# A change to a kernel

A Trainium2 kernel in Tile. Each change is traced through the code before it is run; then its result is given, and at the end why.

## The inputs

From the reference program:

~~~python
D_MODEL = 2048
BATCH = 1
SEQ = 512
DEPTH = 1
DEC_BATCH = 8
DEC_SEQ = 4
PAST_LEN = 4096
PAGE_SIZE = 128
MIX_WIDTH = D_MODEL
ATTN_WIDTH = MIX_WIDTH // 2
POOL_WIDTH = MIX_WIDTH - ATTN_WIDTH
HEAD_DIM = 64
N_HEADS_A = ATTN_WIDTH // HEAD_DIM
DILATED_CONFIGS = ((128, 1), (512, 4), (2048, 16))
MAX_WINDOW = max(w for w, _ in DILATED_CONFIGS)
BLOCK = 128
POOL_WINDOWS = (2, 4, 8, 16)
N_POOL_GROUPS = len(POOL_WINDOWS)
POOL_GROUP_DIM = POOL_WIDTH // N_POOL_GROUPS
POOL_STATE = max(POOL_WINDOWS) - 1
NUM_BUCKETS = 32
MAX_DISTANCE = MAX_WINDOW
D_FF = -(-8 * D_MODEL // (3 * 256)) * 256
IN_COLS = 3 * ATTN_WIDTH + POOL_WIDTH
EPS = 1e-6
kernel_name = "hymba_dilated_pool_decoder_step"
_drawn_inputs = setup_inputs
def setup_inputs(seed: int = 0) -> dict:
    key = jax.random.key(seed)
    ks = jax.random.split(key, 16)
    win_cache = min(MAX_WINDOW, PAST_LEN)
    nrm = jax.random.normal
    f32 = jnp.float32
    return {
        "x_prompt": nrm(ks[0], (BATCH, SEQ, D_MODEL), f32),
        "x_sample": nrm(ks[1], (DEC_BATCH, DEC_SEQ, D_MODEL), f32),
        "cache_k": nrm(ks[2], (DEPTH, DEC_BATCH, win_cache, N_HEADS_A, HEAD_DIM), f32),
        "cache_v": nrm(ks[3], (DEPTH, DEC_BATCH, win_cache, N_HEADS_A, HEAD_DIM), f32),
        "state_pool": nrm(ks[4], (DEPTH, DEC_BATCH, POOL_STATE, POOL_WIDTH), f32),
        "rel_bias": 0.5 * nrm(ks[5], (NUM_BUCKETS, N_HEADS_A), f32),
        "norm_mix": 1.0 + 0.05 * nrm(ks[6], (DEPTH, D_MODEL), f32),
        "w_in": nrm(ks[7], (DEPTH, D_MODEL, IN_COLS), f32) * D_MODEL ** -0.5,
        "w_pool": nrm(ks[8], (DEPTH, N_POOL_GROUPS, POOL_GROUP_DIM, POOL_GROUP_DIM), f32) * POOL_GROUP_DIM ** -0.5,
        "pool_scale": 1.0 + 0.05 * nrm(ks[9], (DEPTH, POOL_WIDTH), f32),
        "w_out": nrm(ks[10], (DEPTH, MIX_WIDTH, D_MODEL), f32) * MIX_WIDTH ** -0.5,
        "norm_ffn": 1.0 + 0.05 * nrm(ks[11], (DEPTH, D_MODEL), f32),
        "w_gate": nrm(ks[12], (DEPTH, D_MODEL, D_FF), f32) * D_MODEL ** -0.5,
        "w_up": nrm(ks[13], (DEPTH, D_MODEL, D_FF), f32) * D_MODEL ** -0.5,
        "w_down": nrm(ks[14], (DEPTH, D_FF, D_MODEL), f32) * D_FF ** -0.5,
        "norm_final": 1.0 + 0.05 * nrm(ks[15], (D_MODEL,), f32),
    }
def setup_inputs(seed=0):
    import zlib
    import numpy as np
    out = dict(_drawn_inputs(seed))
    spreads = {}
    factors = {}
    for name, (base, spread) in spreads.items():
        noise = np.random.default_rng([zlib.crc32(name.encode()), seed]).standard_normal(out[name].shape)
        drawn = base * np.exp(spread * noise) if base else spread * noise
        out[name] = __import__('jax').numpy.asarray(drawn.astype(out[name].dtype))
    for name, factor in factors.items():
        out[name] = (out[name] * factor).astype(out[name].dtype)
    return out
~~~

## The kernel

This version passes the check below. Parts that the changes do not touch are left out, as marked.

~~~python
import math
from collections import deque
from contextlib import ExitStack
import numpy as np
import concourse.bass as bass
import concourse.tile as tile
from concourse import mybir
F32 = mybir.dt.float32
F32R = mybir.dt.float32r
AF = mybir.ActivationFunctionType
ALU = mybir.AluOpType
AX = mybir.AxisListType
PSUM = bass.MemoryType.PSUM
DRAM = bass.MemoryType.DRAM
P = 128
DM = 2048
KT = DM // P
SEQ = 512
DB, DT = 8, 4
NS = DB * DT
TOK = SEQ + NS
HALF = TOK // 2
H, DH = 16, 64
FF = 5632
NFF = FF // P
NB = 32
WC = 2048
EPS = 1e-6
NEG = -1.0e30
CONFIGS = ((128, 1), (512, 4), (2048, 16))
POOL_W = (2, 4, 8, 16)
PST = 15
KEYS = [i for i in range(WC - 512) if i % 16 < DT] + list(range(WC - 512, WC))
NK = len(KEYS)
NJ = NK // P
NL = NK + NS
HL = NL // 2
NK1 = HL - NS
PIECE = 2048
U_ORDER = [6, 7, 4, 5, 2, 3, 0, 1]
CHUNK = 11
def bucket(d):
    if d < NB // 2:
        return max(d, 0)
    v = np.log(np.float32(d) / np.float32(NB // 2)) / np.float32(math.log(WC / (NB // 2))) * np.float32(NB // 2)
    return min(NB // 2 + int(v), NB - 1)
def mult(d):
    return sum(1 for w, s in CONFIGS if 0 <= d <= w and d % s == 0)
def split12(x):
    m, e = np.frexp(np.float64(x))
    hi = np.ldexp(np.round(m * 4096) / 4096, e)
    return np.float32(hi), np.float32(np.float64(x) - hi)
def constants():
    c = {}
# ... lines 55 to 87 left out
    c["sel"] = sel
    c["delta"] = (r[:, None] // NB == np.arange(DT)[None]).astype(np.float32)
    vm = (rb[:, None, None] % 4 == np.arange(4)[None, :, None]) & (rl[:, None, None] == np.arange(P)[None, None] // 64)
    c["vmask"] = vm.astype(np.float32)
    c["sel64"] = ((rh * 32 + rb * 4 + rt)[:, None] == np.arange(64)[None]).astype(np.float32)
    c["rcnt"] = np.ascontiguousarray(np.broadcast_to(1.0 / np.arange(1, 17, dtype=np.float32), (P, 16)))
    c["ident"] = np.eye(P, dtype=np.float32)
    return c
class Stream:
    def __init__(self, nc, pool, units, width, ahead_dma, ahead_prep, held):
        self.nc, self.pool, self.units, self.width = nc, pool, units, width
        self.ahead_dma, self.ahead_prep, self.held = ahead_dma, ahead_prep, held
        self.nd = self.np = self.nu = 0
        self.raw, self.parts = {}, {}
    def load(self, upto):
        while self.nd < min(len(self.units), upto):
            ap = self.units[self.nd]
            t = self.pool.tile([P, self.width, P], F32, tag="raw", name="raw", bufs=self.ahead_dma)
            self.nc.sync.dma_start(t[:, :ap.shape[1]], ap)
            self.raw[self.nd] = (t, ap.shape[1])
            self.nd += 1
    def prep(self, upto):
        nc = self.nc
        bufs = self.ahead_prep + self.held
        while self.np < min(len(self.units), upto):
            self.load(self.np + 1)
            t, n = self.raw.pop(self.np)
            hi = self.pool.tile([P, self.width, P], F32R, tag="whi", name="whi", bufs=bufs)
            lo = self.pool.tile([P, self.width, P], F32R, tag="wlo", name="wlo", bufs=bufs)
            nc.scalar.activation(hi[:, :n], t[:, :n], AF.Copy)
            nc.vector.tensor_sub(lo[:, :n], t[:, :n], hi[:, :n].bitcast(F32))
            self.parts[self.np] = (hi, lo, n)
            self.np += 1
    def next(self):
        self.prep(self.nu + 1 + self.ahead_prep)
        self.load(self.np + self.ahead_dma)
        r = self.parts.pop(self.nu)
        self.nu += 1
        return r
def program(ctx, tc, a):
    nc = tc.nc
    ctx.enter_context(tc.manual_schedule())
    def pool(name, side="left", **k):
        return tc.tile_pool(name=name, bufs=1, side=side, **k)
    cst = ctx.enter_context(pool("cst"))
    dr = ctx.enter_context(tc.tile_pool(name="dr", bufs=1, space=DRAM))
    pacc = ctx.enter_context(tc.tile_pool(name="pacc", bufs=1, space=PSUM))
    dma = nc.sync.dma_start
    gains = cst.tile([P, 3, KT], F32, name="gains")
    nc.scalar.dma_start(gains, a["gains"])
    ones = cst.tile([P, P], F32, name="ones")
    nc.gpsimd.memset(ones, 1.0 / DM)
    fd = dr.tile([H, P, 640], F32, name="fd")
    mixd = [dr.tile([P, TOK], F32, name=f"mixd{i}") for i in range(KT)]
    x1d = [dr.tile([P, TOK], F32, name=f"x1d{i}") for i in range(KT)]
    def two(t):
        return t.rearrange("p (a b) -> p a b", a=2)
    def acc_tile():
        return pacc.tile([P, 2, 512], F32, tag="acc", name="acc", bufs=2)
    def mm3(acc, wh, wl, xh, xl, i, kt, start, stop):
        for h in range(2):
            c = slice(h * HALF, (h + 1) * HALF)
            o = acc[:, h, :HALF]
            nc.tensor.matmul(o, wh[:, i, :], xh[:, kt, c], start=start, stop=False)
            nc.tensor.matmul(o, wh[:, i, :], xl[:, kt, c], start=False, stop=False)
            nc.tensor.matmul(o, wl[:, i, :], xh[:, kt, c], start=False, stop=stop)
    def inv_rms(pool, ssum, banks, out):
        v = pool.tile([P, TOK], F32, name="rv", tag="rv")
        s = pool.tile([P, TOK], F32, name="rs", tag="rs")
        for h in range(2):
            c = slice(h * HALF, (h + 1) * HALF)
            nc.tensor.matmul(banks[h][:, :HALF], ones, ssum[:, c], start=True, stop=True)
            nc.vector.tensor_scalar(v[:, c], banks[h][:, :HALF], EPS, None, op0=ALU.add)
        nc.scalar.activation(s, v, AF.Sqrt)
        nc.vector.reciprocal(out, s)
# ... lines 163 to 166 left out
    UW = 4
    NU = KT // UW
# ... lines 169 to 172 left out
    order += [24 + ft for ft in u_order]
    col = lambda w, nt, u: w[nt][:, UW * u:UW * u + UW, :]
    units = []
    for u in range(NU):
        units += [col(a["w_in"], nt, u) for nt in order[:2]]
    for nt in order[2:]:
        units += [col(a["w_in"], nt, u) for u in range(NU)]
    for i in range(KT // 2):
        for nt in (i, i + KT // 2):
            units += [col(a["w_out"], nt, u) for u in range(NU)]
    chunks = [(c, min(CHUNK, NFF - c)) for c in range(0, NFF, CHUNK)]
    pa = ExitStack()
    wpa = ctx.enter_context(pool("wpa"))
    ws = Stream(nc, wpa, units, UW, 4, 3, 2)
    hp_ = pa.enter_context(pool("hp"))
    hH = hp_.tile([P, KT, TOK], F32R, name="hH")
    hL = hp_.tile([P, KT, TOK], F32R, name="hL")
    rinv = hp_.tile([P, TOK], F32, name="rinv")
    ep = pa.enter_context(pool("ep"))
    psx = ExitStack()
    pS = psx.enter_context(tc.tile_pool(name="pS", bufs=1, space=PSUM))
    accq, acck = acc_tile(), acc_tile()
    with pool("st", side="right") as sp:
        rb33 = sp.tile([NB + 1, H], F32, name="rb33")
        nc.gpsimd.memset(rb33, 1.0)
        nc.scalar.dma_start(rb33[:NB], a["rel_bias"])
        c33 = sp.tile([NB + 1, 640], F32, name="c33")
        nc.scalar.dma_start(c33, a["c33"])
        f_sb = ep.tile([H, 640], F32, name="f_sb", tag="pm")
        fps = pS.tile([P, 2, 512], F32, tag="samp", name="fps")
        for i in range(2):
            nc.tensor.matmul(fps[:H, i, :320], rb33, c33[:, 320 * i:320 * i + 320], start=True, stop=True)
        ssum = sp.tile([P, TOK], F32, name="ssum")
        xts = [None] * KT
        def load_x(lo, hi):
            for kt in range(lo, hi):
                xts[kt] = sp.tile([P, TOK], F32, name="xt", tag="xt", bufs=KT)
                dma(xts[kt], a["xT"][kt])
        def norm_step(kt):
            x = xts[kt]
            gcol = gains[:, 0, kt:kt + 1]
            nc.scalar.activation(hH[:, kt, :], x, AF.Copy, scale=gcol)
            nc.vector.scalar_tensor_tensor(hL[:, kt, :], x, gcol, hH[:, kt, :].bitcast(F32), op0=ALU.mult,
                                           op1=ALU.subtract)
        def square_step(kt):
            if kt == 0:
                nc.scalar.activation(ssum, xts[kt], AF.Square)
            else:
                sq = sp.tile([P, TOK], F32, name="sq", tag="sq", bufs=2)
                nc.scalar.activation(sq, xts[kt], AF.Square)
                nc.vector.tensor_add(ssum, ssum, sq)
        load_x(0, 1)
        ws.load(2)
        load_x(1, 4)
        ws.load(4)
        load_x(4, 8)
        ws.load(5)
        load_x(8, KT)
        nc.vector.tensor_copy(f_sb.rearrange("p (a b) -> p a b", a=2), fps[:H, :, :320])
        norm_step(0)
        ws.prep(2)
        norm_step(1)
        for u in range(NU):
            wq, wk = ws.next(), ws.next()
            for i in range(UW):
                kt = UW * u + i
                if kt + 2 < KT:
                    norm_step(kt + 2)
                square_step(kt)
                for acc, w in ((accq, wq), (acck, wk)):
                    mm3(acc, w[0], w[1], hH, hL, i, kt, kt == 0, kt == KT - 1)
        dma(fd, f_sb[:, None, :].to_broadcast([H, P, 640]))
        inv_rms(sp, ssum, [pS.tile([P, 512], F32, tag=t, name="racc") for t in "ST"], rinv)
    ra = ExitStack()
    at = ra.enter_context(pool("at", side="right"))
    pieces = []
    for g in range(4):
        for kh in range(2):
            for bl in range(4):
                pieces.append((a["ck0"] if kh == 0 else a["ck1"])[g, bl])
        for j in range(NJ):
            pieces.append(a["cv"][g, j])
    NBUF = 3
    loaded = deque()
    state = {"n": 0}
    ident = at.tile([P, P], F32, name="ident")
    rb4 = at.tile([P, H], F32, name="rb4")
    delta = at.tile([P, DT], F32, name="delta")
    bohR = at.tile([P, NL], F32R, name="bohR")
    browR = at.tile([16, NL], F32R, name="browR")
    selR = at.tile([16, P], F32R, name="selR")
    vmask = at.tile([P, 4, P], F32, name="vmask")
    sel64 = at.tile([P, 64], F32, name="sel64")
    btH = at.tile([P, 4, P], F32R, name="btH")
    btL = at.tile([P, 4, P], F32R, name="btL")
    qz = [at.tile([P, 2, 160], F32, name=f"qz{i}") for i in range(4)]
    qd = [at.tile([P, 2, 32], F32, name=f"qd{i}") for i in range(4)]
    kn = [at.tile([P, NS], F32, name=f"kn{i}") for i in range(4)]
    vn = [at.tile([P, P], F32, name=f"vn{i}") for i in range(4)]
    pt7 = at.tile([P, P], F32, name="pt7")
    kvp = [None]
    def load_piece():
        n = state["n"]
        if n < len(pieces):
            src = pieces[n]
            t = kvp[0].tile([P, PIECE], F32, tag="kv", name="kv", bufs=NBUF)
            w = src.shape[1] * src.shape[2]
            v = t[:, :w].rearrange("p (c k) -> p c k", c=src.shape[1])
            dma(v, src)
            loaded.append(v)
            state["n"] = n + 1
    def setup_steps():
        for t in qz + qd + vn + [pt7]:
            nc.gpsimd.memset(t, 0.0)
        with pool("tmp", side="right") as tmp:
# ... lines 288 to 291 left out
            boh = tmp.tile([P, NL], F32, name="boh")
            dma(boh, a["boh"])
            brow = tmp.tile([16, NL], F32, name="brow")
            dma(brow, a["brow"])
            sel = tmp.tile([16, P], F32, name="sel")
# ... lines 297 to 300 left out
            rbH = tmp.tile([P, H], F32R, name="rbH")
            rbL = tmp.tile([P, H], F32R, name="rbL")
            nc.scalar.activation(rbH, rb4, AF.Copy)
            nc.vector.tensor_sub(rbL, rb4, rbH.bitcast(F32))
            nc.scalar.activation(bohR, boh, AF.Copy)
            nc.scalar.activation(browR, brow, AF.Copy)
            nc.scalar.activation(selR, sel, AF.Copy)
            yield
            for src, dst in ((rbH, btH), (rbL, btL)):
                for g in range(4):
                    for hpl in range(2):
                        for hl in range(2):
                            h = 4 * g + 2 * hpl + hl
                            o = dst[:, g, hpl * 64:hpl * 64 + 64].rearrange("p (b l t) -> p b l t", b=DB, l=2)[:, :, hl]
                            nc.vector.tensor_scalar(o, delta[:, None, :].to_broadcast([P, DB, DT]),
                                                    src[:, h:h + 1].bitcast(F32), None, op0=ALU.mult)
                    if g % 2:
                        yield
        kvp[0] = ra.enter_context(pool("kvp", side="right"))
        for _ in range(NBUF):
            load_piece()
        yield
    qT, kT, vT, spl = {}, {}, {}, {}
    def q_out(hp, acc):
        qT[hp] = ep.tile([P, TOK], F32, name="qT", tag="tA")
        nc.vector.scalar_tensor_tensor(two(qT[hp]), acc[:, :, :HALF], DH ** -0.5, two(rinv), op0=ALU.mult, op1=ALU.mult)
    def k_out(hp, acc):
        kT[hp] = ep.tile([P, TOK], F32, name="kT", tag="tB")
        nc.vector.tensor_mul(two(kT[hp]), acc[:, :, :HALF], two(rinv))
        dma(a["k"][hp], kT[hp])
    def v_out(hp, acc):
        vT[hp] = at.tile([P, TOK], F32, name="vT", tag="vT", bufs=2)
        nc.vector.tensor_mul(two(vT[hp]), acc[:, :, :HALF], two(rinv))
        dma(a["v"][hp], vT[hp])
    def spread(hp):
# ... lines 336 to 346 left out
        for n, s in (("q", q), ("k", k)):
            hi = at.tile([P, SEQ], F32R, name=n + "h", tag=n + "h")
            lo = at.tile([P, SEQ], F32R, name=n + "l", tag=n + "l")
# ... lines 350 to 353 left out
    def prompt_steps(hp):
# ... lines 355 to 357 left out
        for s in range(2):
            t = at.tile([P, SEQ], F32, name="th", tag=f"th{s}")
            dma(t, bass.AP(tensor=fd.tensor, offset=fd.offset + (2 * hp + s) * P * 640 + 127, ap=[[639, P], [1, SEQ]]))
            th.append(t)
        pt = pS.tile([P, 4, P], F32, tag="T", name="tps")
        for j in range(4):
            nc.tensor.transpose(pt[:, j], v[:, j * P:(j + 1) * P], ident)
        vtok = at.tile([P, 4, P], F32, name="vtok", tag="vtok")
        nc.vector.tensor_copy(vtok, pt)
        yield
        pt = pS.tile([P, 4, P], F32, tag="T", name="tps")
# ... lines 369 to 371 left out
        ptt = [at.tile([P, 3, SEQ], F32, name="ptt", tag=f"ptt{s}") for s in range(2)]
        probs, sms = {}, {}
        def scores(n):
# ... lines 375 to 378 left out
            ps = pS.tile([P, 512], F32, tag="S", name="S")
# ... lines 380 to 383 left out
            prob = at.tile([P, SEQ], F32, name="prob", tag="prob", bufs=3)
            sm = at.tile([P, 4], F32, name="sm", tag="sm", bufs=4)
# ... lines 386 to 390 left out
        def scaled(n):
            w = (n // 2 + 1) * P
            sm = sms.pop(n)
            nc.vector.reciprocal(sm[:, 3:4], sm[:, 2:3])
            nc.vector.tensor_scalar(probs[n][:, :w], probs[n][:, :w], sm[:, 3:4], None, op0=ALU.mult)
        def turned(n):
            i, s = divmod(n, 2)
            prob = probs.pop(n)
            pt = pS.tile([P, 4, P], F32, tag="T", name="tps")
            for j in range(i + 1):
                nc.tensor.transpose(pt[:, j], prob[:, j * P:(j + 1) * P], ident)
            m = min(i + 1, 3)
            nc.vector.tensor_copy(ptt[s][:, :m, i * P:(i + 1) * P], pt[:, :m])
            if i == 3:
                nc.scalar.activation(ptt[s][:, 1, :P], pt[:, 3], AF.Copy)
# ... lines 406 to 413 left out
        po = pS.tile([P, 512], F32, tag="S", name="O")
# ... lines 415 to 421 left out
        m = at.tile([P, SEQ], F32, name="mp", tag="mp")
# ... lines 423 to 425 left out
    def sample_steps(g):
        ps = pS.tile([P, 2, 512], F32, tag="samp", name="SS")
# ... lines 428 to 447 left out
        sm = at.tile([P, 4], F32, name="sm", tag="sms", bufs=2)
        prob = at.tile([P, NL], F32, name="sprob", tag="sprob")
# ... lines 450 to 457 left out
        ptr = at.tile([P, NJ, P], F32, name="ptr", tag="ptr")
        for half in range(2):
            pt = pS.tile([P, 4, P], F32, tag="T", name="tps")
# ... lines 461 to 472 left out
        pot = pS.tile([P, 2, 512], F32, tag="samp", name="SO")
# ... lines 474 to 487 left out
        vm = at.tile([P, 4, P], F32, name="vm", tag="vm")
# ... lines 489 to 492 left out
        m = at.tile([P, 64], F32, name="ms", tag="ms")
# ... lines 494 to 498 left out
    PAD = 16
    psc = ep.tile([P, 8], F32, name="psc")
    rcnt = ep.tile([P, 16], F32, name="rcnt")
    def u_out(ft, acc):
        g, w = ft // 2, POOL_W[ft // 2]
        st = ep.tile([P, DB, PST], F32, name="st", tag="st")
        dma(st, a["state"][:, ft])
        u = ep.tile([P, PAD + TOK], F32, name="u", tag="tA")
# ... lines 507 to 510 left out
        uc = ep.tile([P, DB, PST + DT], F32, name="uc", tag="uc")
# ... lines 512 to 515 left out
        z = ep.tile([P, TOK], F32, name="z", tag="tB")
        cur, sh, lvl = u, 1, 0
        while sh < w:
            lo = PAD - (w - 2 * sh)
            nxt = ep.tile([P, PAD + SEQ], F32, name="ps", tag=f"ps{lvl % 2}")
# ... lines 521 to 528 left out
        cur, sh, lvl = uc, 1, 0
        while sh < w:
            lo = PST - (w - 2 * sh)
            nxt = ep.tile([P, DB, PST + DT], F32, name="ss", tag=f"ss{lvl % 2}")
            nc.vector.tensor_add(nxt[:, :, lo:], cur[:, :, lo:], cur[:, :, lo - sh:PST + DT - sh])
            cur, sh, lvl = nxt, 2 * sh, lvl + 1
        nc.vector.scalar_tensor_tensor(z[:, SEQ:].rearrange("p (b t) -> p b t", b=DB), cur[:, :, PST:], 1.0 / w,
                                       uc[:, :, PST:], op0=ALU.mult, op1=ALU.subtract)
        yield
        if ft % 2 == 0:
            zH[g] = ep.tile([P, 2, TOK], F32R, name="zH", tag="zH")
            zL[g] = ep.tile([P, 2, TOK], F32R, name="zL", tag="zL")
        nc.scalar.activation(zH[g][:, ft % 2], z, AF.Copy)
        nc.vector.tensor_sub(zL[g][:, ft % 2], z, zH[g][:, ft % 2].bitcast(F32))
    wpp = {}
    def pool_weights(g):
        raw = ep.tile([P, 2, 256], F32, name="wpr", tag="wpr")
        dma(raw, a["w_pool"][:, g])
        wH = ep.tile([P, 2, 256], F32R, name="wpH", tag="wpH")
        wL = ep.tile([P, 2, 256], F32R, name="wpL", tag="wpL")
        nc.scalar.activation(wH, raw, AF.Copy)
        nc.vector.tensor_sub(wL, raw, wH.bitcast(F32))
        wpp[g] = (wH, wL)
    def pool_out(g, psum, done):
        wH, wL = wpp.pop(g)
        for n in range(2):
            m = ep.tile([P, TOK], F32, name="pm", tag="pm")
            for h in range(2):
                o = psum[0].tile([P, 512], F32, tag="T", name="pout", bufs=psum[1])[:, :HALF]
                c = slice(h * HALF, (h + 1) * HALF)
                f = slice(n * P, (n + 1) * P)
                for i in range(2):
                    nc.tensor.matmul(o, wH[:, i, f], zH[g][:, i, c], start=(i == 0), stop=False)
                    nc.tensor.matmul(o, wH[:, i, f], zL[g][:, i, c], start=False, stop=False)
                    nc.tensor.matmul(o, wL[:, i, f], zH[g][:, i, c], start=False, stop=(i == 1))
                nc.vector.tensor_scalar(m[:, c], o, psc[:, 2 * g + n:2 * g + n + 1], None, op0=ALU.mult)
            done(8 + 2 * g + n, m)
            yield
    def project(acc):
        for u in range(NU):
            wh, wl, _ = ws.next()
            for i in range(UW):
                kt = UW * u + i
                mm3(acc, wh, wl, hH, hL, i, kt, kt == 0, kt == KT - 1)
                yield
    def run(gen, n=10 ** 6):
        r = 0
        for _ in range(n):
            r = next(gen, -1)
            if r == -1:
                return -1
        return r or 0
    def finish(queue):
        while queue:
            run(queue.pop())
    SPAN = 3 * KT
    S_FROM, S_TO = 2 * SPAN, 29 * KT
    S_STEPS, P_STEPS = 4 * 16, 16
    clock = {"d": 2 * KT, "s": 0, "p": 0}
    samples = deque()
    prompt = [setup_steps()]
    def tick(lo, hi):
        clock["d"] += 1
        d = clock["d"]
        while prompt and clock["p"] < (d - lo) * P_STEPS / (hi - lo):
            clock["p"] += 1
            if run(prompt[0], 1) < 0:
                prompt.pop()
        while samples and clock["s"] < (d - S_FROM) * S_STEPS / (S_TO - S_FROM):
            r = run(samples[0], 1)
            if r < 0:
                samples.popleft()
            elif r == 0:
                break
            clock["s"] += 1
    for hp in range(8):
        for what, out in enumerate((q_out, k_out, v_out)):
            if hp == 0 and what < 2:
                continue
            acc = acc_tile() if hp else pS.tile([P, 2, 512], F32, tag="samp", name="acc0")
# ... lines 609 to 616 left out
        spread(hp)
        prompt.append(prompt_steps(hp))
        if hp % 2:
            samples.append(sample_steps(hp // 2))
    dma(psc, a["pool_scale"])
    dma(rcnt, a["rcnt"])
    def to_dram(kt, m):
        dma(mixd[kt], m)
    def mix_in(kt, t):
        nc.scalar.activation(mH[:, kt], t, AF.Copy)
        nc.vector.tensor_sub(mL[:, kt], t, mH[:, kt].bitcast(F32))
    staged = deque()
    def mix_load():
        if mixes:
            kt = mixes.popleft()
            t = mp.tile([P, TOK], F32, name="mst", tag="mt", bufs=5)
            dma(t, mixd[kt])
            staged.append((kt, t))
    pb = ExitStack()
    ctx_b = ExitStack()
    mixes = deque()
    pools = deque()
    pp = [pS, 1]
    for n, ft in enumerate(u_order):
        if n == 6:
            finish(prompt)
            while samples:
                run(samples.popleft())
            ra.close()
            psx.close()
            mp = pb.enter_context(pool("mp", side="right"))
            mH = mp.tile([P, KT, TOK], F32R, name="mH")
            mL = mp.tile([P, KT, TOK], F32R, name="mL")
            pp[:] = [pb.enter_context(tc.tile_pool(name="pw", bufs=1, space=PSUM)), 2]
# ... lines 651 to 654 left out
        for i, _ in enumerate(project(acc)):
            tick(8 * SPAN, 8 * SPAN + 3 * KT)
            if pools and run(pools[0], 1) < 0:
                pools.popleft()
            if staged and i % 2 and (n > 6 or i > 5):
                mix_in(*staged.popleft())
                mix_load()
        if n % 2 == 0:
            pool_weights(ft // 2)
        pools.append(u_out(ft, acc))
        run(pools[0], 1)
        if n % 2:
            pools.append(pool_out(ft // 2, pp, to_dram if n < 4 else mix_in))
    m_order = list(range(8)) + [8 + f for f in u_order]
    HK = KT // 2
    T1, T2, T3, T4, B11, B21 = range(6)
    bH = bL = None
    xs = {}
    nts = [nt for i in range(HK) for nt in (i, i + HK)]
    def load_x2(n):
        if n < KT:
            xs[n] = mp.tile([P, TOK], F32, name="xr", tag="mt", bufs=5)
            dma(xs[n], a["xT"][nts[n]])
    load_x2(0)
    for n, nt in enumerate(nts):
        load_x2(n + 1)
        acc = acc_tile()
        for u in range(NU):
            wh, wl, _ = ws.next()
            for i in range(UW):
                j = UW * u + i
                if pools and run(pools[0], 1) < 0:
                    pools.popleft()
                mm3(acc, wh, wl, mH, mL, i, m_order[j], j == 0, j == KT - 1)
        if bH is None:
            assert not pools
            pa.close()
            bp = ctx_b.enter_context(pool("bp"))
            bH = bp.tile([P, 6, HK, HALF], F32R, name="bH")
            bL = bp.tile([P, 6, HK, HALF], F32R, name="bL")
            rinv2 = bp.tile([P, TOK], F32, name="rinv2")
            ssum2 = bp.tile([P, TOK], F32, name="ssum2")
        x1 = mp.tile([P, TOK], F32, name="x1", tag="mt", bufs=5)
        nc.vector.tensor_add(two(x1), acc[:, :, :HALF], two(xs.pop(n)))
        dma(x1d[nt], x1)
        if n % 2 == 0:
            h = mp.tile([P, 2, TOK], F32, name="h", tag="h")
        nc.scalar.activation(h[:, n % 2], x1, AF.Copy, scale=gains[:, 1, nt:nt + 1])
        if n == 0:
            nc.scalar.activation(ssum2, x1, AF.Square)
        else:
            sq = mp.tile([P, TOK], F32, name="sq2", tag="mt", bufs=5)
            nc.scalar.activation(sq, x1, AF.Square)
            nc.vector.tensor_add(ssum2, ssum2, sq)
        if n % 2:
            k = n // 2
            t = mp.tile([P, 4, HALF], F32, name="t", tag="t")
            q = lambda i, j: h[:, i, j * HALF:(j + 1) * HALF]
            nc.vector.tensor_sub(t[:, 0], q(0, 1), q(0, 0))
            nc.vector.tensor_sub(t[:, 1], q(1, 1), t[:, 0])
            nc.vector.tensor_sub(t[:, 2], q(1, 1), q(0, 1))
            nc.vector.tensor_sub(t[:, 3], q(1, 0), t[:, 1])
            nc.scalar.activation(bH[:, 4:, k], h[:, :, :HALF], AF.Copy)
            nc.vector.tensor_sub(bL[:, 4:, k], h[:, :, :HALF], bH[:, 4:, k].bitcast(F32))
            nc.scalar.activation(bH[:, :4, k], t, AF.Copy)
            nc.vector.tensor_sub(bL[:, :4, k], t, bH[:, :4, k].bitcast(F32))
    HF = NFF // 2
    class Winograd:
        P1, P2, P6, P5, P7, P4, P3 = range(7)
        ORDER = (P2, P6, P5, P7, P1, P4, P3)
        def __init__(self, pairs, raw, ops, sums, out):
            self.pairs, self.raw, self.ops, self.sums, self.out = pairs, raw, ops, sums, out
            seq = [(0, self.P1)]
            for i in range(len(pairs)):
                for p in self.ORDER:
                    seq.append((i + 1, p) if p == self.P1 else (i, p))
            self.seq = [x for x in seq if x[0] < len(pairs)]
            self.np, self.nl, self.q, self.s, self.parts, self.bank, self.cp = 0, 0, {}, {}, {}, {}, {}
        def load(self, upto):
            while self.nl < min(upto, len(self.pairs)):
                i = self.nl
                for what in ("a11", "a12", "a21", "a22"):
                    for u in range(2):
                        self.load_unit(i, what, u)
                self.nl += 1
        def load_unit(self, i, what, u):
            if (i, what, u) in self.q:
                return
            pool, tag, bufs = self.raw[what]
            t = pool.tile([P, UW, P], F32, name=what, tag=tag, bufs=bufs)
            w, n0, n1 = self.pairs[i]
            k = (HK if what[2] == "2" else 0) + UW * u
            dma(t, w[n1 if what[1] == "2" else n0][:, k:k + UW, :])
            self.q[i, what, u] = t
        def prep(self, upto):
            while self.np < min(upto, 2 * len(self.seq)):
                (i, p), u = self.seq[self.np // 2], self.np % 2
                r = lambda what: self.q[i, what, u]
                new = lambda tag: self.sums.tile([P, UW, P], F32, name=tag, tag=tag, bufs=2)
                if p == self.P1:
                    x = r("a11")
                elif p == self.P2:
                    x = r("a12")
                elif p == self.P6:
                    s1, x = new("s1"), new("s2")
                    nc.vector.tensor_add(s1, r("a21"), r("a22"))
                    nc.vector.tensor_sub(x, s1, r("a11"))
                    self.s[i, 1, u], self.s[i, 2, u] = s1, x
                elif p == self.P5:
                    x = self.s.pop((i, 1, u))
                elif p == self.P7:
                    x = new("s3")
                    nc.vector.tensor_sub(x, r("a11"), r("a21"))
                    del self.q[i, "a21", u], self.q[i, "a11", u]
                elif p == self.P4:
                    x = self.q.pop((i, "a22", u))
                else:
                    x = new("s3")
                    nc.vector.tensor_sub(x, self.q.pop((i, "a12", u)), self.s.pop((i, 2, u)))
                hi = wpa.tile([P, UW, P], F32R, tag="whi", name="whi", bufs=5)
                lo = wpa.tile([P, UW, P], F32R, tag="wlo", name="wlo", bufs=5)
                nc.scalar.activation(hi, x, AF.Copy)
                nc.vector.tensor_sub(lo, x, hi.bitcast(F32))
                self.parts[self.np] = (hi, lo)
                self.np += 1
        def run(self, between=None):
            for n, (i, p) in enumerate(self.seq):
                if p == self.P1:
                    self.load(i + 2)
                name = {self.P2: "Y", self.P5: "Z", self.P3: "Z"}.get(p, "X")
                start = p in (self.P1, self.P2, self.P5)
                if start:
                    self.bank[i, name] = pC.tile([P, 512], F32, name=name, tag=name, bufs=2 if name == "X" else 1)
                o = self.bank[i, name][:, :HALF]
                bh, bl = self.ops(p)
                for u in range(2):
                    self.prep(2 * n + u + 4)
                    wh, wl = self.parts.pop(2 * n + u)
                    for j in range(UW):
                        k = UW * u + j
                        first, last = start and k == 0, k == HK - 1
                        nc.tensor.matmul(o, wh[:, j], bh[:, k], start=first, stop=False, skip_group_check=True)
                        nc.tensor.matmul(o, wh[:, j], bl[:, k], start=False, stop=False, skip_group_check=True)
                        nc.tensor.matmul(o, wl[:, j], bh[:, k], start=False, stop=last, skip_group_check=True)
                if between:
                    between(n)
                self.out(self, i, p, o)
    fc = ExitStack()
    pC = None
    gd = [dr.tile([P, 2, TOK], F32, name=f"gd{i}") for i in range(HF)]
    pairs = [(a[w], p, p + HF) for p in range(HF) for w in ("w_gate", "w_up")]
    raws = {"a11": (wpa, "raw", 4)}
    ops = {}
    cur = {}
    def ff_out(wn, i, p, o):
        if p == wn.P1:
            cur[i] = fp.tile([P, 2, TOK], F32, name="gu", tag=f"gu{i % 2}")
        r = cur[i]
        c = lambda x, y: r[:, x, y * HALF:(y + 1) * HALF]
        if p in (wn.P1, wn.P6, wn.P7):
            t = fp.tile([P, HALF], F32, name="cp", tag=f"cp{p}")
            nc.scalar.activation(t, o, AF.Copy)
            wn.cp[i, p] = t
        if p == wn.P2:
            nc.vector.tensor_add(c(0, 0), o, wn.cp.pop((i, wn.P1)))
        elif p == wn.P7:
            nc.vector.tensor_add(c(1, 1), wn.bank[i, "Z"][:, :HALF], wn.cp.pop((i, wn.P7)))
        elif p == wn.P4:
            nc.scalar.activation(c(1, 0), o, AF.Copy)
        elif p == wn.P3:
            nc.vector.tensor_add(c(0, 1), o, wn.cp.pop((i, wn.P6)))
            r2 = rinv2[:, None, :].to_broadcast([P, 2, TOK])
            nc.vector.tensor_mul(r, r, r2)
            if i % 2 == 0:
                nc.scalar.activation(r, r, AF.Silu)
            else:
                g = cur.pop(i - 1)
                nc.vector.tensor_mul(g, g, r)
                dma(gd[i // 2], g)
                del cur[i]
    wn = Winograd(pairs, raws, lambda p: ops[p], None, ff_out)
    wn.load_unit(0, "a11", 0)
    wn.load_unit(0, "a11", 1)
    wn.prep(2)
    pb.close()
    fp = fc.enter_context(pool("fp", side="right"))
    pC = fc.enter_context(tc.tile_pool(name="pC", bufs=1, space=PSUM))
    for w in ("a12", "a21", "a22"):
        raws[w] = (fp, w, 4)
    wn.sums = fp
    wn.load(1)
    b22H = fp.tile([P, HK, HALF], F32R, name="b22H")
    b22L = fp.tile([P, HK, HALF], F32R, name="b22L")
    for p, n in ((wn.P1, B11), (wn.P2, B21), (wn.P6, T2), (wn.P5, T1), (wn.P7, T3), (wn.P4, T4)):
        ops[p] = (bH[:, n], bL[:, n])
    ops[wn.P3] = (b22H, b22L)
    b22 = {}
    def between(n):
        if n == 0:
            racc = acc_tile()
            inv_rms(fp, ssum2, (racc[:, 0], racc[:, 1]), rinv2)
        if n < 4:
            for k in (2 * n, 2 * n + 1):
                b22[k] = fp.tile([P, HALF], F32, name="b22", tag="b22", bufs=4)
                dma(b22[k], x1d[HK + k][:, HALF:])
        if 1 <= n < 5:
            for k in (2 * n - 2, 2 * n - 1):
                gcol = gains[:, 1, HK + k:HK + k + 1]
                nc.scalar.activation(b22H[:, k], b22[k], AF.Copy, scale=gcol)
                nc.vector.scalar_tensor_tensor(b22L[:, k], b22[k], gcol, b22H[:, k].bitcast(F32), op0=ALU.mult,
                                               op1=ALU.subtract)
    wn.run(between)
    fc.close()
    ctx_b.close()
    fq = ctx.enter_context(pool("fq"))
    pac2 = ctx.enter_context(tc.tile_pool(name="pac2", bufs=1, space=PSUM))
    ws = Stream(nc, wpa, [a["w_down"][nt][:, k:min(k + UW, c + n), :] for c, n in chunks for nt in range(KT)
                          for k in range(c, c + n, UW)], UW, 4, 3, 2)
    ws.prep(1)
    x2 = fq.tile([P, KT, TOK], F32, name="x2")
    ssum3 = fq.tile([P, TOK], F32, name="ssum3")
    rinv3 = fq.tile([P, TOK], F32, name="rinv3")
    parts = {}
    def load_g(c):
        c0, n = chunks[c]
        gH = fq.tile([P, CHUNK, TOK], F32R, name="gH", tag="gH", bufs=2)
        gL = fq.tile([P, CHUNK, TOK], F32R, name="gL", tag="gL", bufs=2)
        parts[c] = (gH, gL)
        for f in range(n):
            t = fq.tile([P, TOK], F32, name="gst", tag="gst", bufs=3)
            dma(t, gd[(c0 + f) % HF][:, (c0 + f) // HF])
            nc.scalar.activation(gH[:, f], t, AF.Copy)
            nc.vector.tensor_sub(gL[:, f], t, gH[:, f].bitcast(F32))
            yield
    flip = [0]
    def acc4():
        flip[0] ^= 1
        if flip[0]:
            return pac2.tile([P, 2, 512], F32, tag="acc2", name="acc2", bufs=2)
        return acc_tile()
# ... lines 895 to 897 left out
    for ci, (c0, n) in enumerate(chunks):
        gH, gL = parts.pop(ci)
        last = ci == len(chunks) - 1
        ahead = load_g(ci + 1) if not last else None
        for nt in range(KT):
            acc = acc4()
            k = 0
            while k < n:
                wh, wl, m = ws.next()
                for i in range(m):
                    mm3(acc, wh, wl, gH, gL, i, k, k == 0, k == n - 1)
                    k += 1
            if ahead and nt > 1:
                run(ahead, 1)
            nc.vector.tensor_add(two(x2[:, nt]), acc[:, :, :HALF], two(x2[:, nt]))
            if last:
                if nt == 0:
                    nc.scalar.activation(ssum3, x2[:, nt], AF.Square)
                else:
                    sq = fq.tile([P, TOK], F32, name="sq3", tag="sq3", bufs=2)
                    nc.scalar.activation(sq, x2[:, nt], AF.Square)
                    nc.vector.tensor_add(ssum3, ssum3, sq)
    racc = acc4()
    inv_rms(fq, ssum3, (racc[:, 0], racc[:, 1]), rinv3)
    for nt in range(KT):
        nc.vector.scalar_tensor_tensor(x2[:, nt], x2[:, nt], gains[:, 2, nt:nt + 1], rinv3, op0=ALU.mult, op1=ALU.mult)
        dma(a["y"][nt], x2[:, nt])
def kernel(**inputs):
# ... lines 926 to 929 left out
    def tiles(w):
        k, n = w.shape
        return con(w.reshape(k // P, P, n // P, P).transpose(2, 1, 0, 3))
# ... lines 933 to 954 left out
    a = {n: nc.dram_tensor(n, v.shape, mybir.dt.from_np(v.dtype), kind="ExternalInput").ap() for n, v in ins.items()}
    for n, s in outs.items():
        a[n] = nc.dram_tensor(n, s, F32, kind="ExternalOutput").ap()
# ... lines 958 to 964 left out
    sp = res["sp"].reshape(8 * P, DB, PST).transpose(1, 2, 0)
    return (con(y[:SEQ])[None], con(y[SEQ:]).reshape(DB, DT, DM),
            con(k[:SEQ]).reshape(1, 1, SEQ, H, DH), con(v[:SEQ]).reshape(1, 1, SEQ, H, DH), con(pp)[None, None],
            con(k[SEQ:]).reshape(1, DB, DT, H, DH), con(v[SEQ:]).reshape(1, DB, DT, H, DH), con(sp)[None])
~~~

## The check

Each version is built for the chip and then run in the instruction-level simulator with its race detector on. The run must end, and the outputs must be finite and agree with the reference within bounds. A version can fail by a data race, a semaphore race, a deadlock, NaN or inf, wrong values, a read of memory that it has not written, or a refusal by the build. The simulator fills memory that was never written with NaN and refuses most reads of bytes that still belong to an earlier tile. Tile gives a tile its slot at its first write; tiles of one tag take their slots in the order in which the code first writes them, while other ready work may be reordered; a deadlock over slots is found when the kernel is built.

## Change 1, to the kernel above

~~~diff
--- before.py
+++ after.py
@@ -97,7 +97,7 @@
     def __init__(self, nc, pool, units, width, ahead_dma, ahead_prep, held):
         self.nc, self.pool, self.units, self.width = nc, pool, units, width
         self.ahead_dma, self.ahead_prep, self.held = ahead_dma, ahead_prep, held
-        self.nd = self.np = self.nu = 0
+        self.nd = self.nh = self.np = self.nu = 0
         self.raw, self.parts = {}, {}
     def load(self, upto):
         while self.nd < min(len(self.units), upto):
@@ -109,12 +109,17 @@
     def prep(self, upto):
         nc = self.nc
         bufs = self.ahead_prep + self.held
-        while self.np < min(len(self.units), upto):
-            self.load(self.np + 1)
-            t, n = self.raw.pop(self.np)
-            hi = self.pool.tile([P, self.width, P], F32R, tag="whi", name="whi", bufs=bufs)
-            lo = self.pool.tile([P, self.width, P], F32R, tag="wlo", name="wlo", bufs=bufs)
-            nc.scalar.activation(hi[:, :n], t[:, :n], AF.Copy)
+        upto = min(len(self.units), upto)
+        while self.np < upto:
+            while self.nh < min(len(self.units), self.np + 2):
+                self.load(self.nh + 1)
+                t, n = self.raw.pop(self.nh)
+                hi = self.pool.tile([P, self.width, P], F32R, tag="whi", name="whi", bufs=bufs)
+                nc.scalar.activation(hi[:, :n], t[:, :n], AF.Copy)
+                self.parts[self.nh] = (t, hi, n)
+                self.nh += 1
+            t, hi, n = self.parts[self.np]
+            lo = self.pool.tile([P, self.width, P], F32R, tag="wlo", name="wlo", bufs=bufs - 1)
             nc.vector.tensor_sub(lo[:, :n], t[:, :n], hi[:, :n].bitcast(F32))
             self.parts[self.np] = (hi, lo, n)
             self.np += 1
@@ -667,7 +672,7 @@
             pools.append(pool_out(ft // 2, pp, to_dram if n < 4 else mix_in))
     m_order = list(range(8)) + [8 + f for f in u_order]
     HK = KT // 2
-    T1, T2, T3, T4, B11, B21 = range(6)
+    B11, B21, T2, T1, T3, T4 = range(6)
     bH = bL = None
     xs = {}
     nts = [nt for i in range(HK) for nt in (i, i + HK)]
@@ -690,8 +695,8 @@
             assert not pools
             pa.close()
             bp = ctx_b.enter_context(pool("bp"))
-            bH = bp.tile([P, 6, HK, HALF], F32R, name="bH")
-            bL = bp.tile([P, 6, HK, HALF], F32R, name="bL")
+            bH = [bp.tile([P, HK, HALF], F32R, name=f"bH{i}") for i in range(6)]
+            bL = [bp.tile([P, HK, HALF], F32R, name=f"bL{i}") for i in range(6)]
             rinv2 = bp.tile([P, TOK], F32, name="rinv2")
             ssum2 = bp.tile([P, TOK], F32, name="ssum2")
         x1 = mp.tile([P, TOK], F32, name="x1", tag="mt", bufs=5)
@@ -714,10 +719,9 @@
             nc.vector.tensor_sub(t[:, 1], q(1, 1), t[:, 0])
             nc.vector.tensor_sub(t[:, 2], q(1, 1), q(0, 1))
             nc.vector.tensor_sub(t[:, 3], q(1, 0), t[:, 1])
-            nc.scalar.activation(bH[:, 4:, k], h[:, :, :HALF], AF.Copy)
-            nc.vector.tensor_sub(bL[:, 4:, k], h[:, :, :HALF], bH[:, 4:, k].bitcast(F32))
-            nc.scalar.activation(bH[:, :4, k], t, AF.Copy)
-            nc.vector.tensor_sub(bL[:, :4, k], t, bH[:, :4, k].bitcast(F32))
+            for n, x in ((B11, q(0, 0)), (B21, q(1, 0)), (T1, t[:, 0]), (T2, t[:, 1]), (T3, t[:, 2]), (T4, t[:, 3])):
+                nc.scalar.activation(bH[n][:, k], x, AF.Copy)
+                nc.vector.tensor_sub(bL[n][:, k], x, bH[n][:, k].bitcast(F32))
     HF = NFF // 2
     class Winograd:
         P1, P2, P6, P5, P7, P4, P3 = range(7)
@@ -729,7 +733,9 @@
                 for p in self.ORDER:
                     seq.append((i + 1, p) if p == self.P1 else (i, p))
             self.seq = [x for x in seq if x[0] < len(pairs)]
-            self.np, self.nl, self.q, self.s, self.parts, self.bank, self.cp = 0, 0, {}, {}, {}, {}, {}
+            self.np = self.nh = self.nl = 0
+            self.q, self.s, self.parts, self.bank, self.cp = {}, {}, {}, {}, {}
+            self.later = deque()
         def load(self, upto):
             while self.nl < min(upto, len(self.pairs)):
                 i = self.nl
@@ -747,8 +753,18 @@
             dma(t, w[n1 if what[1] == "2" else n0][:, k:k + UW, :])
             self.q[i, what, u] = t
         def prep(self, upto):
-            while self.np < min(upto, 2 * len(self.seq)):
-                (i, p), u = self.seq[self.np // 2], self.np % 2
+            upto = min(upto, 2 * len(self.seq))
+            while self.np < upto:
+                while self.nh < min(2 * len(self.seq), self.np + 2):
+                    self.high()
+                x, hi = self.parts[self.np]
+                lo = wpa.tile([P, UW, P], F32R, tag="wlo", name="wlo", bufs=4)
+                nc.vector.tensor_sub(lo, x, hi.bitcast(F32))
+                self.parts[self.np] = (hi, lo)
+                self.np += 1
+        def high(self):
+            if True:
+                (i, p), u = self.seq[self.nh // 2], self.nh % 2
                 r = lambda what: self.q[i, what, u]
                 new = lambda tag: self.sums.tile([P, UW, P], F32, name=tag, tag=tag, bufs=2)
                 if p == self.P1:
@@ -772,11 +788,9 @@
                     x = new("s3")
                     nc.vector.tensor_sub(x, self.q.pop((i, "a12", u)), self.s.pop((i, 2, u)))
                 hi = wpa.tile([P, UW, P], F32R, tag="whi", name="whi", bufs=5)
-                lo = wpa.tile([P, UW, P], F32R, tag="wlo", name="wlo", bufs=5)
                 nc.scalar.activation(hi, x, AF.Copy)
-                nc.vector.tensor_sub(lo, x, hi.bitcast(F32))
-                self.parts[self.np] = (hi, lo)
-                self.np += 1
+                self.parts[self.nh] = (x, hi)
+                self.nh += 1
         def run(self, between=None):
             for n, (i, p) in enumerate(self.seq):
                 if p == self.P1:
@@ -788,7 +802,9 @@
                 o = self.bank[i, name][:, :HALF]
                 bh, bl = self.ops(p)
                 for u in range(2):
-                    self.prep(2 * n + u + 4)
+                    self.prep(2 * n + u + 3)
+                    if self.later:
+                        self.later.popleft()()
                     wh, wl = self.parts.pop(2 * n + u)
                     for j in range(UW):
                         k = UW * u + j
@@ -823,19 +839,20 @@
             nc.scalar.activation(c(1, 0), o, AF.Copy)
         elif p == wn.P3:
             nc.vector.tensor_add(c(0, 1), o, wn.cp.pop((i, wn.P6)))
-            r2 = rinv2[:, None, :].to_broadcast([P, 2, TOK])
-            nc.vector.tensor_mul(r, r, r2)
+            for n in range(2):
+                wn.later.append(lambda n=n: nc.vector.tensor_mul(r[:, n], r[:, n], rinv2))
             if i % 2 == 0:
-                nc.scalar.activation(r, r, AF.Silu)
+                wn.later.append(lambda: nc.scalar.activation(r, r, AF.Silu))
             else:
                 g = cur.pop(i - 1)
-                nc.vector.tensor_mul(g, g, r)
-                dma(gd[i // 2], g)
                 del cur[i]
+                for n in range(2):
+                    wn.later.append(lambda n=n: nc.vector.tensor_mul(g[:, n], g[:, n], r[:, n]))
+                wn.later.append(lambda: dma(gd[i // 2], g))
     wn = Winograd(pairs, raws, lambda p: ops[p], None, ff_out)
     wn.load_unit(0, "a11", 0)
     wn.load_unit(0, "a11", 1)
-    wn.prep(2)
+    wn.prep(1)
     pb.close()
     fp = fc.enter_context(pool("fp", side="right"))
     pC = fc.enter_context(tc.tile_pool(name="pC", bufs=1, space=PSUM))
@@ -846,7 +863,7 @@
     b22H = fp.tile([P, HK, HALF], F32R, name="b22H")
     b22L = fp.tile([P, HK, HALF], F32R, name="b22L")
     for p, n in ((wn.P1, B11), (wn.P2, B21), (wn.P6, T2), (wn.P5, T1), (wn.P7, T3), (wn.P4, T4)):
-        ops[p] = (bH[:, n], bL[:, n])
+        ops[p] = (bH[n], bL[n])
     ops[wn.P3] = (b22H, b22L)
     b22 = {}
     def between(n):
@@ -864,6 +881,8 @@
                 nc.vector.scalar_tensor_tensor(b22L[:, k], b22[k], gcol, b22H[:, k].bitcast(F32), op0=ALU.mult,
                                                op1=ALU.subtract)
     wn.run(between)
+    while wn.later:
+        wn.later.popleft()()
     fc.close()
     ctx_b.close()
     fq = ctx.enter_context(pool("fq"))
@@ -881,7 +900,7 @@
         gL = fq.tile([P, CHUNK, TOK], F32R, name="gL", tag="gL", bufs=2)
         parts[c] = (gH, gL)
         for f in range(n):
-            t = fq.tile([P, TOK], F32, name="gst", tag="gst", bufs=3)
+            t = fq.tile([P, TOK], F32, name="gst", tag="gst", bufs=6)
             dma(t, gd[(c0 + f) % HF][:, (c0 + f) // HF])
             nc.scalar.activation(gH[:, f], t, AF.Copy)
             nc.vector.tensor_sub(gL[:, f], t, gH[:, f].bitcast(F32))
~~~

### Trace

**Step 1. The hunks in order.**
- `Stream.__init__`: adds the counter `nh`.
- `Stream.prep`: splits the hi copy (ScalarE) from the lo subtraction (VectorE). Hi runs one unit further ahead. Tag `whi` keeps `bufs`; tag `wlo` gets `bufs - 1`.
- Index names: `B11, B21, T2, T1, T3, T4 = range(6)`.
- `bH`, `bL`: six tiles each, `[P, HK, HALF]`, instead of one with a leading 6.
- Filling of `bH`, `bL`: six pairs of copy and subtraction, in a loop whose variable is also `n`.
- `Winograd`: adds `nh` and `later`; `prep` calls `high()`. `wlo` has 4 buffers, `whi` 5.
- `run`: `prep(2 * n + u + 3)`, then one deferred item is popped per half step.
- `ff_out`: the `rinv2` multiply, Silu, gate multiply and the DMA to `gd` are deferred.
- `wn.prep(1)`, `ops[p] = (bH[n], bL[n])`, a drain of `later` after the run, `gst` from 3 to 6 buffers.

**Step 2. Stream counts at the first use.**
`ws = Stream(nc, wpa, units, UW, 4, 3, 2)` gives `ahead_prep = 3`, `held = 2`, `bufs = 5`. So `whi` has 5 slots and `wlo` has 4.

`ws.prep(2)`: at np=0, `while self.nh < min(len(self.units), self.np + 2)` makes hi0 and hi1, then lo0. At np=1 it makes hi2, then lo1.

The loop `for u in range(NU)` opens with `wq, wk = ws.next(), ws.next()`. The first next has nu=0 and calls `prep(4)`. At np=2 come hi3 and lo2; at np=3 come hi4 and lo3. Now hi0..hi4 fill 5 slots and lo0..lo3 fill 4.

The second next has nu=1 and calls `prep(5)`. At np=4, nh must reach 6, so hi5 is written; then lo4. Hi5 needs the slot of hi0, and lo4 needs the slot of lo0. Both belong to `wq`, none of whose matmuls has been issued at this point.

**Step 3. Can `wq` be released before hi5 and lo4 run?**
The matmuls that use `wq` are in the inner loop over `i` = 0..3, with kt = 0..3. `mm3` reads `xh[:, kt, c]` from `hH` and `xl[:, kt, c]` from `hL`. Only `norm_step(0)` and `norm_step(1)` precede the two nexts. `norm_step(2)` comes from `if kt + 2 < KT: norm_step(kt + 2)` at i=0, after both nexts.

On ScalarE the order is: hi5, `hH[:, 2]`, and so on. Hi5 waits for the last read of hi0, the matmul at kt=3. That matmul needs `hH[:, 3]`, and the one at kt=2 needs `hH[:, 2]`. Both copies stand behind hi5 in ScalarE's FIFO. The cycle is hi5 → matmuls of hi0 → `hH[:, 2]` → hi5.

VectorE has a second cycle. Lo4 waits for `wl[:, i, :]` of lo0, read up to kt=3. Those matmuls sit in PE program order behind the kt=2 matmuls that read `hL[:, 2]`, written by VectorE behind lo4.

The Trainium skill states that ScalarE and VectorE queues are strict FIFO. Could the scheduler place `norm_step(2)` ahead of hi5? `ctx.enter_context(tc.manual_schedule())` points to the written order being kept per engine. If ready work were moved past the blocked copy, the cycle would dissolve; that is the remaining uncertainty.

**Step 4. Did the old counts fit?**
Old: `prep(4)` makes parts 0..3, then `prep(5)` makes part 4. That is 5 live parts in 5 slots, two of them held. `held = 2` is exactly this pair. The new code needs 6 hi and 5 lo there, against 5 and 4. Later, `project` holds one unit: hi nu..nu+4 is 5 and lo nu..nu+3 is 4, which fits. Only the paired q/k loop breaks.

**Step 5. `bH`/`bL`.**
Does the inner `n` damage the outer loop? `k = n // 2` is taken before it, nothing after it in the body reads `n`, and `enumerate` rebinds it. T1..T4 take `t[:, 0]`..`t[:, 3]`, and B11 and B21 take `q(0, 0)` and `q(1, 0)`, as before. `ops` uses the same names. Values hold.

**Step 6. Winograd look-ahead.**
`wn.prep(1)` makes hi0, hi1 and lo0 from `a11` only, so `sums=None` is not touched. In `run`, np reaches 2n+u+3 and nh reaches 2n+u+4: four hi in 5 slots and three lo in 4. `s3` has 2 buffers. Its third tile is P3 u0, high index six past P7 u0's, and lo trails by one, so its old lo subtraction is already issued. This closes.

**Step 7. Deferred work and the `gu` tags.**
`cur[i]` uses tag `gu{i % 2}` with one buffer. The order is P1(2), P4(1), P3(1), P2(2), P6(2), P5(2). P3(1) queues five items: r0, r1, g0, g1, DMA. Step P2(2) pops r0 and r1. Then `ff_out` for P2(2) does `tensor_add(c(0, 0), ...)`, the first write of pair 2's tile in `gu0`. That slot still holds `g` of pair 0, whose multiplies come at P6(2) and whose DMA comes at P5(2).

VectorE would wait in that add for the release of `g`, while the multiplies that lead to the release stand behind it on VectorE. This is another slot cycle of the same kind. For pair 0, the three items are gone by P6(1); `gu0` is first reused at pair 2, so it comes first there. Previously the multiply and DMA were issued in P3(1), ahead of that add.

The lambdas bind `n=n`, and `r` and `g` are locals of their own call, so values would be right if the order allowed it.

**Step 8. The tail.**
The drain runs before `fc.close()`. `fq` in bytes per partition: x2 34816, gH/gL 95744, gst 13056, sq3 4352, four TOK tiles 8704, total 156672. `wpa` is 26624 and `cst` adds 704, giving 184000 in all, well under about 208 KiB. The last stream holds one unit, so its counts fit. Operands stay on ScalarE and VectorE, with no new PSUM access.

**Step 9. Weighing.**
No value fault or race appeared. Two places ask for a slot whose release depends on later work on the same in-order engine. The first met is hi5 with lo4 in the q/k loop at u=0; the second is `gu0` at pair 2. With written order kept per engine, the first is certain and would be reported as a slot deadlock at build time. The forecast is a deadlock.

Verdict before the run: it deadlocks (chance of passing: 7 in 100).

### Result

The version deadlocked.

~~~text
DeadlockException: Deadlock detected!
Tile wlo_205 (needed by I-206, InstTensorTensor from kernel.py::123) is waiting for a slot of tag 'wlo' (without tag= or offset=, a tile's tag is its name) of pool 'wpa' (bufs=4); all of that tag's slots are held by wlo_181, wlo_185, wlo_191, wlo_195.
Tile raw_207 (needed by I-208, InstDMACopy from kernel.py::106) is waiting for a slot of tag 'raw' (without tag= or offset=, a tile's tag is its name) of pool 'wpa' (bufs=4); all of that tag's slots are held by raw_156, raw_197, raw_199, raw_201.
Tile whi_203 (needed by I-204, InstActivation from kernel.py::118) is waiting for a slot of tag 'whi' (without tag= or offset=, a tile's tag is its name) of pool 'wpa' (bufs=5); all of that tag's slots are held by whi_177, whi_179, whi_183, whi_189, whi_193.
If the tiles on a line above must be live at the same time, raise bufs= for their tag or give some of them another tag.
  line 977, in kernel: with tile.TileContext(nc) as tc, ExitStack() as ctx:
~~~

## Trying a fix

Steps 2 and 3 found it: wlo_205 is lo4, blocked by lo0 to lo3 (wlo_181 to wlo_195); whi_203 is hi5, blocked by hi0 to hi4; raw_207 waits behind lo4. The second next must stay one unit shorter. Step 7's gu0 needs a second slot.

~~~diff
--- before.py
+++ after.py
@@ -124,6 +124,6 @@
             self.parts[self.np] = (hi, lo, n)
             self.np += 1
-    def next(self):
-        self.prep(self.nu + 1 + self.ahead_prep)
+    def next(self, held=0):
+        self.prep(self.nu + 1 + self.ahead_prep - held)
         self.load(self.np + self.ahead_dma)
         r = self.parts.pop(self.nu)
@@ -239,5 +239,5 @@
         norm_step(1)
         for u in range(NU):
-            wq, wk = ws.next(), ws.next()
+            wq, wk = ws.next(), ws.next(1)
             for i in range(UW):
                 kt = UW * u + i
@@ -825,5 +825,5 @@
     def ff_out(wn, i, p, o):
         if p == wn.P1:
-            cur[i] = fp.tile([P, 2, TOK], F32, name="gu", tag=f"gu{i % 2}")
+            cur[i] = fp.tile([P, 2, TOK], F32, name="gu", tag=f"gu{i % 2}", bufs=2 - i % 2)
         r = cur[i]
         c = lambda x, y: r[:, x, y * HALF:(y + 1) * HALF]
~~~

With both units of a pair held, five hi and four lo now fit; refills come after the pair's matmuls. Pair 2 writes the second gu0 slot, and pair 4 reuses pair 0's after its DMA. That adds 4352 bytes in fp, reaching about 215424 beside bp, wpa and cst, below the earlier 227392 peak with bp and mp. Left-out lines and a third hidden cycle remain the risk. Chance of passing: 88 in 100.

The patched version passed the check.

The run confirms that the patched version builds and passes the simulator's check; it was not run on a chip. The patch cures the fault. During each q/k pair's matmuls it gives up one unit of hi and lo look-ahead, and `gu0` costs 4352 bytes. "The second next must stay one unit shorter" is too strong: a smaller look-ahead on every call also fits. The `gu0` hunk was not tested alone, so its need is not proven.

## Why change 1 failed

The deciding rule, a slot waiting on work behind it on an in-order engine, comes from the code's written order, which `tc.manual_schedule()` keeps per engine. Before the change, hi and lo both stopped at unit 4 with five slots each. The same rule covers `gu0`: there the gate multiply and the DMA to `gd` were written ahead of the add that reuses the slot.

On a chip. The build stops while the instructions are being ordered, so no program exists and nothing reaches a chip.

The trace in hindsight. The forecast was right. Steps 2 and 3 decided it and hold. The result settles the doubt in step 3 whether ready work would be moved past the blocked copy: it was not. The trace did not name the third waiting tile, `raw_207`, which is a consequence of lo4. Step 7's second cycle, on `gu0` at pair 2, recounts correctly, but no message reports it, so its failure is not shown by a run. The patched version removes it with `bufs=2 - i % 2`, which gives even pairs two slots. Steps 2, 3 and 7 rest on printed lines, while step 8's total assumes that lines 895 to 897, left out, allocate nothing more; step 3 inferred the kept order from `manual_schedule`.

To carry over. When a producer is made to run further ahead, a tag loses a slot, or a tile's last use is deferred, recount the live tiles of each tag where the most units are held at once, here two `next()` calls in a row. Then check whether the oldest tile's release needs, directly or through another engine, work written later on the in-order engine that waits for the slot.
